# A change to a kernel

A Trainium2 kernel in Tile. Each change is traced through the code before it is run; then its result is given, and at the end why.

## The inputs

From the reference program:

~~~python
D_MODEL = 1024
BATCH = 1
SEQ = 512
DEPTH = 2
CTX_LEN = 256
GRID_W = 64
D_MIX = D_MODEL
HEAD_DIM = 64
ATTN_HEADS = D_MIX // 2 // HEAD_DIM
ATTN_KV_HEADS = ATTN_HEADS // 4
ATTN_GROUP = ATTN_HEADS // ATTN_KV_HEADS
WINDOW = 128
ATTN_BLOCK = 128
ROPE_BASE = 10000.0
ROPE_AXIS_DIM = HEAD_DIM // 2
M_HEADS = D_MIX // 4 // HEAD_DIM
M_WIDTH = M_HEADS * HEAD_DIM
M_CHUNK = 64
G_HEADS = D_MIX // 4 // HEAD_DIM
G_WIDTH = G_HEADS * HEAD_DIM
G_CHUNK = 64
GLA_RANK = 16
GLA_TAU = 16.0
D_FF = 4 * D_MODEL
EPS = 1e-6
IN_SPLITS = (ATTN_HEADS * HEAD_DIM, ATTN_KV_HEADS * HEAD_DIM, ATTN_KV_HEADS * HEAD_DIM,
             M_WIDTH, M_WIDTH, M_WIDTH, M_WIDTH, 2 * M_HEADS, 2 * M_HEADS,
             G_WIDTH, G_WIDTH, G_WIDTH, G_WIDTH, 2 * GLA_RANK)
IN_COLS = sum(IN_SPLITS)
kernel_name = 'hymba_style_flow_backbone'
F32 = jnp.float32
_drawn_inputs = setup_inputs
def setup_inputs(seed: int = 0) -> dict:
    key = jax.random.key(seed)
    ks = jax.random.split(key, 20)
    def nrm(k, shape, scale):
        return jax.random.normal(k, shape, F32) * scale
    return {
        'x': nrm(ks[0], (BATCH, SEQ, D_MODEL), 1.0),
        'c': nrm(ks[1], (BATCH, D_MODEL), 1.0),
        'ctx': nrm(ks[2], (BATCH, CTX_LEN, D_MODEL), 1.0),
        'c_ctx': nrm(ks[3], (D_MODEL,), 1.0),
        'w_ada': nrm(ks[4], (DEPTH, D_MODEL, 6 * D_MODEL), 0.5 * D_MODEL ** -0.5),
        'b_ada': nrm(ks[5], (DEPTH, 6 * D_MODEL), 0.02),
        'norm1_g': 1.0 + nrm(ks[6], (DEPTH, D_MODEL), 0.05),
        'norm2_g': 1.0 + nrm(ks[7], (DEPTH, D_MODEL), 0.05),
        'w_in': nrm(ks[8], (DEPTH, D_MODEL, IN_COLS), D_MODEL ** -0.5),
        'attn_sink': nrm(ks[9], (DEPTH, ATTN_HEADS), 0.5),
        'm_i_bias': nrm(ks[10], (DEPTH, 2, M_HEADS), 0.1),
        'm_f_bias': 3.0 + 3.0 * jax.random.uniform(ks[11], (DEPTH, 2, M_HEADS), F32),
        'm_norm_g': 1.0 + nrm(ks[12], (DEPTH, M_WIDTH), 0.05),
        'g_wa2': nrm(ks[13], (DEPTH, 2, GLA_RANK, G_WIDTH), GLA_RANK ** -0.5),
        'g_ba': nrm(ks[14], (DEPTH, 2, G_WIDTH), 0.1),
        'g_norm_g': 1.0 + nrm(ks[15], (DEPTH, G_WIDTH), 0.05),
        'w_out': nrm(ks[16], (DEPTH, D_MIX, D_MODEL), D_MIX ** -0.5),
        'w_mlp1': nrm(ks[17], (DEPTH, D_MODEL, D_FF), D_MODEL ** -0.5),
        'w_mlp2': nrm(ks[18], (DEPTH, D_FF, D_MODEL), D_FF ** -0.5),
        'final_g': 1.0 + nrm(ks[19], (D_MODEL,), 0.05),
    }
def setup_inputs(seed=0):
    import zlib
    import numpy as np
    out = dict(_drawn_inputs(seed))
    spreads = {}
    factors = {'norm1_g': 2.731,
     'attn_sink': 64.0,
     'm_i_bias': 64.0,
     'm_norm_g': 8.0,
     'g_ba': 8.0,
     'g_norm_g': 8.0,
     'norm2_g': 2.782}
    for name, (base, spread) in spreads.items():
        noise = np.random.default_rng([zlib.crc32(name.encode()), seed]).standard_normal(out[name].shape)
        drawn = base * np.exp(spread * noise) if base else spread * noise
        out[name] = __import__('jax').numpy.asarray(drawn.astype(out[name].dtype))
    for name, factor in factors.items():
        out[name] = (out[name] * factor).astype(out[name].dtype)
    return out
~~~

## The kernel

This version passes the check below. Parts that the changes do not touch are left out, as marked.

~~~python
from contextlib import ExitStack
import numpy as np
import concourse.bass as bass
import concourse.tile as tile
from concourse import mybir
from concourse._compat import with_exitstack
F32 = mybir.dt.float32
F32R = mybir.dt.float32r
I32 = mybir.dt.int32
BF16 = mybir.dt.bfloat16
AF = mybir.ActivationFunctionType
ALU = mybir.AluOpType
AX = mybir.AxisListType
PSUM = bass.MemoryType.PSUM
DRAM = bass.MemoryType.DRAM
P = 128
D = 1024
KD = D // P
DEPTH = 2
NCTX = 256
NLAT = 512
T = NCTX + NLAT
NT = T // P
DFF = 4096
HD = 64
EPS = 1e-6
NEG = -1.0e30
CH = 512
GRID_W = 64
W_COLS = {"n1": [(640, 128), (1792, 40), (2832, 32)], "ak": [(512, 128)], "aq0": [(0, 256)], "aq1": [(256, 256)],
          "mk": [(1024, 256)], "mv": [(1280, 256)], "mq": [(768, 256)], "gk": [(2064, 256)], "gv": [(2320, 256)],
          "gq": [(1808, 256)], "mo": [(1536, 256)], "gg": [(2576, 256)]}
W_AT, W_SIZE = {}, 0
# ... lines 34 to 36 left out
LAT, CTX = 0, 1
GROUPS = {CTX: (0, NCTX), LAT: (NCTX, T)}
ORDER = {0: [0, 1, 2, 3, 4, 5], 1: [1, 0, 5, 4, 3, 2]}
NST = 4
NQ = 2
HIP = 3000
NDR = 4
# ... lines 44 to 55 left out
    inv = (10000.0 ** (-np.arange(0, 32, 2, dtype=np.float32) / np.float32(32))).astype(np.float32)
    tok = np.arange(NLAT)
    row = (tok // GRID_W).astype(np.float32)
    col = (tok % GRID_W).astype(np.float32)
    cos = np.zeros((P, NLAT), np.float32)
    sin = np.zeros((P, NLAT), np.float32)
    for p in range(P):
        d = p % HD
        ang = ((row if d < 32 else col) * inv[d % 16]).astype(np.float32)
        cos[p] = np.cos(ang)
        sin[p] = np.sin(ang) * (-1.0 if (d % 32) < 16 else 1.0)
    bam = np.ones((P, 1), np.float32)
    bam[97] = 0.0
    a = [("ident", ident)]
    b = [("mprev", np.where(r >= s, 0.0, NEG)), ("mnext", np.where(r <= s, 0.0, NEG)),
         ("tf", tf), ("tb", tb), ("gf", gf), ("gb", gb), ("gmf", gmf), ("cm", cm), ("cmt", cmt), ("cos", cos), ("sin", sin)]
    def pack(items):
        at, o = {}, 0
        for n, v in items:
            at[n] = (o, v.shape[1])
            o += v.shape[1]
        return at, np.ascontiguousarray(np.concatenate([v for _, v in items], 1).astype(np.float32))
    return pack(a), pack(b)
(AAT, ACONST), (BAT, BCONST) = shape_constants()
class Cols:
    def __init__(self, t, off):
        self.t, self.off = t, off
    def __getitem__(self, key):
        return self.t[key[0], key[1].start - self.off:key[1].stop - self.off]
@with_exitstack
def hybrid_backbone(ctx: ExitStack, tc: tile.TileContext, aconst, front, xt, w_ada, w_in, w_out, w_mlp1, w_mlp2, head_bias,
                    head_gain, decay_w, final_g, bconst, out):
    nc = tc.nc
    V, S, G, TE = nc.vector, nc.scalar, nc.gpsimd, nc.tensor
    dma = nc.sync.dma_start
    S.preload_act_table_set("natural_log_exp_and_others")
    def sbpool(name, bufs=1, **kw):
        return tc.tile_pool(name=name, bufs=bufs, reuse_waits="tile", **kw)
    cp = ctx.enter_context(sbpool("cp"))
    hp = ctx.enter_context(sbpool("hp"))
    wp = ctx.enter_context(sbpool("wp", 2))
    stg = ctx.enter_context(sbpool("stg"))
    pp = ctx.enter_context(tc.tile_pool(name="pp", bufs=1, space=PSUM))
    dp = ctx.enter_context(tc.tile_pool(name="dp", bufs=1, space=DRAM))
    def ps_g(n=512):
        return pp.tile([P, n], F32, tag="g", name="psg", bufs=2)
    def st1(shape, name, dt=F32):
        return stg.tile(shape, dt, tag="st", name=name, bufs=NST)
    def nc1(shape, name, dt=F32):
        return stg.tile(shape, dt, tag="nc", name=name, bufs=4)
    def nx1(shape, name):
        return stg.tile(shape, F32, tag="nx", name=name, bufs=4)
    def pspool(name):
        return tc.tile_pool(name=name, bufs=1, space=PSUM, reuse_waits="tile")
    ps0 = ExitStack()
    pm0 = ps0.enter_context(pspool("pm0"))
    def ps_m(shape):
        return pm0.tile(shape, F32, tag="m", name="psm", bufs=2)
    def ps_m3(shape):
        return pm0.tile(shape, F32, tag="m3", name="psm", bufs=3)
    side_psum = {"pool": pm0}
    def ps_n(n=512):
        return side_psum["pool"].tile([P, n], F32, tag="n", name="psn", bufs=1)
    gcount = [0]
    def ps_w():
        gcount[0] += 1
        if gcount[0] % 5 > 2:
            return ps_g()
        return side_psum["pool"].tile([P, 512], F32, tag="gx", name="psg", bufs=3)
    def ps_a():
        return side_psum["pool"].tile([P, 512], F32, tag="pada", name="psa", bufs=2)
    ac = cp.tile([P, ACONST.shape[1]], F32, name="ac")
    dma(ac, aconst)
    nb = BAT["tf"][0]
    kc = {}
    def CV(n):
        if n in AAT:
            o, w = AAT[n]
            return ac[:, o:o + w]
        o, w = BAT[n]
        return kc["bk"][:, o - nb:o - nb + w]
    ident = CV("ident")
    cst = cp.tile([P, 1], F32, name="cst")
    V.memset(cst, 1.0)
    one_c = cst
    prms = cp.tile([P, DEPTH * 64], F32, name="pr")
    prm = [prms[:, l * 64:l * 64 + 64] for l in range(DEPTH)]
    sT = cp.tile([P, KD, 32], F32, name="sT")
    V.memset(sT, 0.0)
    mods = [cp.tile([P, 48, 2], F32, name=f"mods{l}") for l in range(DEPTH)]
    amod = [cp.tile([P, 2, KD, 2], F32, name=f"amod{l}") for l in range(DEPTH)]
    last_load = [None]
    def ada_rows(l, n, pool=None, bufs=None, pf=None):
        pb = (pf or ps_g)()
        ps = pb[:, 0:256]
        raws = []
        for h in range(2):
            raws.append((pool or wq["pool"]).tile([P, 4, 256], F32, tag="raw", name="raw", bufs=bufs or wq["raw"]))
            last_load[0] = dma(raws[h], w_ada[l, n, h]).ins
        sb = wp.tile([P, 256], F32, tag="adas", name="adas", bufs=2)
        with tc.high_priority(2 * HIP):
            for h in (1, 0):
                for g in range(4):
                    TE.matmul(ps[32 * g:32 * g + 32, :], lhsT=sT[:, 4 * h + g, :], rhs=raws[h][:, g, :],
                              start=(h == 1), stop=(h == 0))
            pm = ada_turn(pb)
        if pm is not None:
            ada_cols(pm)
        S.copy(sb, ps)
        held.append((l, n, sb))
    held = []
    def ada_turn(pb):
        if not held:
            return None
        pm = pb[:, 256:512].rearrange("p (j r) -> p j r", j=2)
        for j in range(2):
            TE.transpose(pm[:, j, :], held[0][2][:, j * P:(j + 1) * P], ident)
        return pm
    def ada_cols(pm):
        l, n, sb = held.pop(0)
        md = mods[l][:, n * 2:(n + 1) * 2, :]
        V.tensor_reduce(md, pm.rearrange("p j (g c) -> p j c g", g=4)[:, :, 0:2, :], axis=AX.X, op=ALU.add)
        V.tensor_tensor(md, md, prm[l][:, n * 2:(n + 1) * 2].unsqueeze(2).to_broadcast([P, 2, 2]), op=ALU.add)
        if n % 12 in (4, 5, 6, 7):
            w, d0 = n // 12, n % 12 * 2 - 8
            V.scalar_tensor_tensor(amod[l][:, w, d0:d0 + 2], mods[l][:, n * 2:(n + 1) * 2, :], 1.0,
                                   prm[l][:, 48 + 8 * w + d0:50 + 8 * w + d0].unsqueeze(2).to_broadcast([P, 2, 2]),
                                   op0=ALU.add, op1=ALU.mult)
    def ada(l, units, *a):
        for n in units:
            ada_rows(l, n, *a)
    def split(hi, lo, f):
        S.copy(hi, f)
        V.tensor_tensor(lo, f, hi.bitcast(F32), op=ALU.subtract)
    wq = {}
    def open_w(name, raw):
        wq["cm"] = sbpool(name)
        wq["pool"], wq["raw"] = wq["cm"].__enter__(), raw
    open_w("wq0", 3)
    def in_cols(l, name):
        o, n = W_AT[name]
        return lambda k0: w_in[l, o + k0 * P * n:o + (k0 + 4) * P * n].rearrange("(p k f) -> p k f", p=P, k=4)
    def load_w(src, n, order=(0, 4), pool=None):
        his, los = {}, {}
        for k0 in order:
            raw = wq["pool"].tile([P, 4, n], F32, tag="raw", name="raw", bufs=wq["raw"])
            dma(raw, src(k0))
            his[k0] = (pool or wq["pool"]).tile([P, 4, n], F32R, tag="whi", name="whi", bufs=2 if pool else 3)
            los[k0] = (pool or wq["pool"]).tile([P, 4, n], F32R, tag="wlo", name="wlo", bufs=2 if pool else 3)
            split(his[k0], los[k0], raw)
        return (lambda k, a, b: his[k & 4][:, k % 4, a:b]), (lambda k, a, b: los[k & 4][:, k % 4, a:b])
    def mm3(ps, ah, al, bh, bl, ks=range(KD), more=False):
        kw = {"skip_group_check": True} if more else {}
        for k in ks:
            TE.matmul(ps, lhsT=ah(k), rhs=bh(k), start=k == ks[0] and not more, stop=False, **kw)
            TE.matmul(ps, lhsT=ah(k), rhs=bl(k), start=False, stop=False, **kw)
            TE.matmul(ps, lhsT=al(k), rhs=bh(k), start=False, stop=k == ks[-1], **kw)
    H = [hp.tile([P, KD, T], F32R, tag=f"h{n}", name=f"h{n}") for n in "hl"]
    hh = {g: tuple(t[:, :, a:b] for t in H) for g, (a, b) in GROUPS.items()}
    def hx(t0, t1):
        grp = CTX if t0 < NCTX else LAT
        o = GROUPS[grp][0]
        xh, xl = hh[grp]
        return (lambda k: xh[:, k, t0 - o:t1 - o]), (lambda k: xl[:, k, t0 - o:t1 - o])
    ones = cp.tile([P, P], F32, name="ones")
    V.memset(ones, 1.0)
    def newton(v, new):
        y, t = new("nwy"), new("nwt")
        S.activation(y, v, AF.Ln)
        S.activation(y, y, AF.Exp, scale=-0.5)
        S.activation(t, y, AF.Square)
        V.scalar_tensor_tensor(t, t, -0.5, v, op0=ALU.mult, op1=ALU.mult)
        V.scalar_tensor_tensor(y, t, 1.5, y, op0=ALU.add, op1=ALU.mult)
        return y
    def add_square(acc, X, d, t0, t1):
        if d == 0:
            S.activation(acc[:, t0:t1], X[d][:, t0:t1], AF.Square)
            return
        for a in range(t0, t1, 256):
            sq = st1([P, 256], "sq")
            S.activation(sq, X[d][:, a:a + 256], AF.Square)
            V.tensor_tensor(acc[:, a:a + 256], acc[:, a:a + 256], sq, op=ALU.add)
    def norm_rows(acc, t0, t1, new, ps=None):
        if ps is None:
            ps = ps_n(t1 - t0)
            TE.matmul(ps, lhsT=ones, rhs=acc[:, t0:t1], start=True, stop=True)
        v = new("nv")
        V.tensor_scalar(v, ps, 1.0 / D, EPS, op0=ALU.mult, op1=ALU.add)
        return newton(v, new)
    def norm_apply(l, w, X, rs, t0, t1, d, new):
        n = t1 - t0
        grp = CTX if t0 < NCTX else LAT
        o = t0 - GROUPS[grp][0]
        hi, lo = hh[grp]
# ... lines 250 to 261 left out
    def norm_mod(l, w, X, acc, t0, t1):
        rs = norm_rows(acc, t0, t1, lambda nm: nc1([P, t1 - t0], nm))
        for d in range(KD):
            norm_apply(l, w, X, rs, t0, t1, d, nx1)
    todo = []
    def ada_some(n=1):
        for _ in range(min(n, len(todo))):
            ada(*todo.pop(0))
    def proj_T(l, name, ranges, evict, na=0):
        n = W_AT[name][1]
        hi, lo = load_w(in_cols(l, name), n)
        ada_some(na)
        for m in range(n // P):
            for t0, t1 in ranges:
                xh, xl = hx(t0, t1)
                ps = ps_g()[:, :t1 - t0]
                mm3(ps, lambda k: hi(k, m * P, (m + 1) * P), lambda k: lo(k, m * P, (m + 1) * P), xh, xl)
                evict(ps, m, t0, t1)
    def proj_N(l, name, tiles, evict, na=0):
        n = W_AT[name][1]
        hi, lo = load_w(in_cols(l, name), n)
        ada_some(na)
        for t in tiles:
            xh, xl = hx(t * P, (t + 1) * P)
            ps = ps_g()[:, :n]
            mm3(ps, xh, xl, lambda k: hi(k, 0, n), lambda k: lo(k, 0, n))
            evict(ps, t)
    def log_sigmoid(dst, src, a):
        S.activation(a, src, AF.Abs)
        S.activation(a, a, AF.Exp, scale=-1.0)
        S.activation(a, a, AF.Ln, bias=one_c)
        V.scalar_tensor_tensor(dst, src, 0.0, a, op0=ALU.min, op1=ALU.subtract)
    xdram = dp.tile([KD, P, T], F32, name="xdram")
    adram = [dp.tile([4 * P, T], F32, name=f"adram{l}") for l in range(DEPTH)]
    qdram = [dp.tile([4 * P, T], F32, name=f"qdram{l}") for l in range(DEPTH)]
    gndram = [dp.tile([T, 512], F32, name=f"gndram{l}") for l in range(DEPTH)]
    gqdram = [dp.tile([2 * P, T], F32, name=f"gqdram{l}") for l in range(DEPTH)]
    gtdram = [dp.tile([T, 512], F32, name=f"gtdram{l}") for l in range(DEPTH)]
    mrow = [dp.tile([2, 2, 4, T], F32, name=f"mrow{l}") for l in range(DEPTH)]
    bmask = cp.tile([P, 2, P], BF16, name="bmask")
    def silu_rows(pool, cr):
        ce = pool.tile([16, P], F32, tag="ce", name="ce", bufs=1)
        S.activation(ce, cr, AF.Exp, scale=-1.0)
        V.tensor_scalar(ce, ce, 1.0, None, op0=ALU.add)
        V.reciprocal(ce, ce)
        V.tensor_tensor(ce, ce, cr, op=ALU.mult)
        pc = ps_n(16)
        TE.transpose(pc, ce, ident[0:16, 0:16])
        V.tensor_copy(sT[:, :, 0:2].rearrange("p k j -> p j k"), pc.rearrange("p (j k) -> p j k", j=2))
    def param_rows(rows):
        pt = ps_n(P)
        TE.transpose(pt, rows, ident)
        V.tensor_copy(prms, pt)
    xpool = sbpool("xp", side="right")
    xp = xpool.__enter__()
    X = [xp.tile([P, T], F32, tag=f"x{d}", name=f"x{d}") for d in range(KD)]
    acc = xp.tile([P, T], F32, tag="acc", name="acc")
    NW = 200
    RALL = [(NCTX, T), (0, NCTX)]
    R3 = [(NCTX, NCTX + 256), (NCTX + 256, T), (0, NCTX)]
    all_tiles = [2, 3, 4, 5, 0, 1]
    def n1_rows(pss, w, ks):
        hi, lo = w
        for k in ks:
            for i, t in enumerate(all_tiles):
                xh, xl_ = hx(t * P, (t + 1) * P)
                ps = pss[i // 2][:, i % 2, 0:NW]
                for n, (u, v) in enumerate(((xh(k), hi(k, 0, NW)), (xh(k), lo(k, 0, NW)), (xl_(k), hi(k, 0, NW)))):
                    TE.matmul(ps, lhsT=u, rhs=v, start=(k == 0 and n == 0 and i % 2 == 0),
                              stop=(k == KD - 1 and n == 2 and i % 2 == 1), skip_group_check=True)
    with sbpool("xl", 6) as xl:
        fr = xl.tile([P, 2 * P], F32, tag="fr", name="fr", bufs=1)
# ... lines 334 to 339 left out
        for j in range(4):
            pr = [xl.tile([P, T], F32, tag=f"sq{i}", name="sq", bufs=2) for i in range(2)]
# ... lines 342 to 348 left out
        for t0, t1 in RALL:
            rss[t0] = norm_rows(None, t0, t1, lambda nm: xl.tile([P, t1 - t0], F32, tag=f"{nm}{t0}", name=nm, bufs=1),
                                pss[t0])
        def norm_pair(j):
            for d in (2 * j, 2 * j + 1):
                for t0, t1 in RALL:
                    norm_apply(0, 0, X, rss[t0], t0, t1, d, lambda shape, nm: xl.tile(
                        [P, NLAT], F32, tag=nm, name=nm, bufs=3 if nm == "xn" else 2)[:, 0:shape[1]])
        def n1_pair(j):
            n1_rows(n1ps, n1w, (2 * j, 2 * j + 1))
        for j in range(4):
            ada_rows(0, j, xl, 9, lambda: ps_m([P, 512]))
            ada_rows(0, j + 4, xl, 9, lambda: ps_m([P, 512]))
            if j == 0:
                n1w = load_w(in_cols(0, "n1"), NW)
# ... lines 364 to 371 left out
    bias2 = cp.tile([P, DEPTH * 24], F32, name="bias")
    with tc.issue_after(last_load[0]):
        dma(bias2, head_bias.rearrange("(o n) -> o n", o=1).to_broadcast([P, DEPTH * 24]))
        bst = stg.tile([P, nb], F32, tag="st", name="bst", bufs=NST)
        dma(bst, bconst[:, 0:nb])
    V.tensor_copy(bmask.rearrange("p a r -> p (a r)"), bst)
    SHUF = [(i + 16) % 32 for i in range(32)]
    for l in range(DEPTH):
        last = l == DEPTH - 1
        outr = [(NCTX, T)] if last else RALL
        halves = [(NCTX, NCTX + 256), (NCTX + 256, T)] + ([] if last else [(0, NCTX)])
        out_tiles = list(range(2, NT)) if last else list(range(NT))
        gate_tiles = [t for t in all_tiles if t in out_tiles]
        bs = bias2[:, l * 24:l * 24 + 24]
        kcm = ExitStack()
        kp = kcm.enter_context(sbpool(f"kp{l}"))
        bk = kc["bk"] = kp.tile([P, BCONST.shape[1] - nb], F32, name="bk")
        with tc.issue_after(last_load[0]):
            dma(bk, bconst[:, nb:])
        bident = kp.tile([P, P], BF16, name="bident")
        V.tensor_copy(bident, ident)
        BD = kp.tile([P, 2, 2, 2, 2, 65], F32, name="BD")
        glr = kp.tile([P, NT, 32], F32, name="glr")
        nf = kp.tile([P, NT, 8], F32, name="nf")
        NI = kp.tile([P, NT, 64], F32, name="NI")
        NF = kp.tile([P, NT, 64], F32, name="NF")
# ... lines 398 to 402 left out
        vst = a1.tile([P, NT, 2, 2, 64], F32R, tag="vst", name="vst")
        def ev_n1(ps, t):
            V.tensor_tensor(NI[:, t:t + 2, :].rearrange("p t (d e) -> p t d e", d=2)[:, :, :, 0:4],
                            ps[:, :, 128:136].rearrange("p t (d e) -> p t d e", d=2),
                            bs[:, 8:16].rearrange("p (d e) -> p d e", d=2).unsqueeze(1).to_broadcast([P, 2, 2, 4]), op=ALU.add)
            V.tensor_tensor(nf[:, t:t + 2, :], ps[:, :, 136:144], bs[:, 16:24].unsqueeze(1).to_broadcast([P, 2, 8]), op=ALU.add)
            S.copy(glr[:, t:t + 2, :], ps[:, :, NW - 32:NW])
            split(vst[:, t:t + 2, :, 0, :], vst[:, t:t + 2, :, 1, :], ps[:, :, 0:128].rearrange("p t (k e) -> p t k e", k=2))
        if l:
            n1w = load_w(in_cols(l, "n1"), NW)
            n1ps = []
            for i, t in enumerate(all_tiles):
# ... lines 415 to 418 left out
                for k in range(KD):
                    for n, (u, v) in enumerate(((xh(k), n1w[0](k, 0, NW)), (xh(k), n1w[1](k, 0, NW)), (xl_(k), n1w[0](k, 0, NW)))):
                        TE.matmul(ps, lhsT=u, rhs=v, start=(k == 0 and n == 0 and i % 2 == 0),
                                  stop=(k == KD - 1 and n == 2 and i % 2 == 1), skip_group_check=True)
                if i % 2:
                    ev_n1(n1ps[-1], t - 1)
        else:
            for i in range(3):
                ev_n1(n1ps[i], all_tiles[2 * i])
        with tc.issue_after(last_load[0]):
            for d in range(KD):
                t0 = NCTX if last else 0
                dma(xdram[d, :, t0:T], X[d][:, t0:T])
        xpool.__exit__(None, None, None)
        ps0.close()
        todo[:] = [(l, [u]) for u in range(8, 24)]
        mix = ExitStack()
        mcm = ExitStack()
# ... lines 437 to 439 left out
        def m1(shape, name):
            return gp.tile(shape, F32, tag="m1", name=name, bufs=6)
        def m3(shape, name):
            return mp.tile(shape, F32, tag="m3", name=name, bufs=6)
        def m2(shape, name):
            return gp.tile(shape, F32, tag="m2", name=name, bufs=4)
        def g1(shape, name):
            return gp.tile(shape, F32, tag="g1", name=name, bufs=2)
        def g3(shape, name):
            return gp.tile(shape, F32, tag="g3", name=name, bufs=2)
        def g2(shape, name):
            return gp.tile(shape, F32, tag="g2", name=name, bufs=4)
        def small(pool, shape, name, bufs=2):
            return pool.tile(shape, F32, tag=name, name=name, bufs=bufs)
        def pm1(shape):
            return pq.tile(shape, F32, tag="mg1", name="psm", bufs=1)
        def pm2(shape):
            return pq.tile(shape, F32, tag="mg2", name="psm", bufs=2)
        def pg1(shape):
            return pq.tile(shape, F32, tag="gg1", name="psl", bufs=1)
        def pg2(shape):
            return pq.tile(shape, F32, tag="gg2", name="psl", bufs=2)
        bc = mp.tile([P, 512], F32, tag="bc", name="bc")
        dma(bc, head_gain[l].rearrange("(o n) -> o n", o=1).to_broadcast([P, 512]))
        def rope(raw, scale, o):
            sw = st1([P, 256], "sw")
            V.stream_shuffle(sw, raw, SHUF)
            V.scalar_tensor_tensor(sw, sw, scale, CV("sin")[:, o:o + 256], op0=ALU.mult, op1=ALU.mult)
            V.scalar_tensor_tensor(raw, raw, scale, CV("cos")[:, o:o + 256], op0=ALU.mult, op1=ALU.mult)
            G.tensor_tensor(raw, raw, sw, op=ALU.add)
        kst = [[a1.tile([P, T], F32R, tag="kst", name="kst", bufs=4) for _ in range(2)] for _ in range(2)]
        def pair_split(raw, n, dst0, dst1):
            S.copy(dst0[0:64], raw[0:64])
            V.tensor_tensor(dst0[64:128], raw[0:64], dst0[0:64].bitcast(F32), op=ALU.subtract)
            S.copy(dst1[64:128], raw[64:128])
            V.tensor_tensor(dst1[0:64], raw[64:128], dst1[64:128].bitcast(F32), op=ALU.subtract)
        def ev_k(ps, m, t0, t1):
            n = t1 - t0
            raw = st1([P, 256], "rin")[:, 0:n]
            S.copy(raw, ps)
            if t0 >= NCTX:
                rope(raw, 1.0, t0 - NCTX)
            pair_split(raw, n, kst[0][0][:, t0:t1], kst[1][1][:, t0:t1])
            S.copy(kst[0][1][64:128, t0:t1], raw[0:64])
            V.tensor_tensor(kst[0][1][0:64, t0:t1], raw[0:64], kst[0][0][0:64, t0:t1].bitcast(F32), op=ALU.subtract)
            S.copy(kst[1][0][0:64, t0:t1], raw[64:128])
            V.tensor_tensor(kst[1][0][64:128, t0:t1], raw[64:128], kst[1][1][64:128, t0:t1].bitcast(F32),
                            op=ALU.subtract)
        def ev_q(base):
            def f(ps, m, t0, t1):
                raw = st1([P, 256], "rin")[:, 0:t1 - t0]
                if t0 >= NCTX:
                    S.copy(raw, ps)
                    rope(raw, 0.125, t0 - NCTX)
                else:
                    S.activation(raw, ps, AF.Copy, scale=0.125)
                dma(qdram[l][(base + m) * P:(base + m + 1) * P, t0:t1], raw)
            return f
        GL = mp.tile([P, NT, 512], F32, tag="GL", name="GL")
# ... lines 499 to 510 left out
        def ps_s():
            return pa_.tile([P, 2 * 2 * P], F32, tag="psc", name="psc", bufs=3)
        proj_T(l, "ak", R3, ev_k, 0)
        with tc.high_priority(HIP):
# ... lines 515 to 517 left out
            RC, RB, RM, RW = [m3([64, NT, P], n) for n in ("RC", "RB", "RM", "RW")]
# ... lines 519 to 530 left out
            MP = small(mp, [64, NT], "MP", 1)
            ML = small(mp, [64, NT], "ML", 1)
# ... lines 533 to 552 left out
        for t0 in range(0, NT, 2):
# ... lines 554 to 571 left out
        with tc.high_priority(HIP):
            def a_load(pr):
                qr = a2.tile([P, T], F32, tag="qr", name="qr")
                t0 = NCTX if last else 0
                dma(qr[:, t0:T], qdram[l][pr * P:(pr + 1) * P, t0:T])
                qst = [a2.tile([P, T], F32R, tag="qst", name="qst", bufs=NQ) for _ in range(2)]
                pair_split(qr[:, t0:T], T - t0, qst[0][:, t0:T], qst[1][:, t0:T])
                return qst
            def a_scores(pr, t, qst):
# ... lines 581 to 589 left out
                pc = pa_.tile([P, 2, 2 * P], F32, tag="psc", name="psc", bufs=3)
                sc = []
                for i in range(2):
                    q = qst[i][:, t * P:(t + 1) * P]
                    for b in range(2):
                        TE.matmul(pc[:, i, :], lhsT=q, rhs=kst[kv][b][:, 0:NCTX], start=(b == 0 and i == 0),
                                  stop=(b == 1 and i == 1), skip_group_check=True)
                V.tensor_reduce(mx[:, :, 0], pc, axis=AX.X, op=ALU.max)
                for i in range(2 if nl else 0):
                    q = qst[i][:, t * P:(t + 1) * P]
                    ps = pa_.tile([P, nl * P], F32, tag="psc", name="psc", bufs=3)
# ... lines 601 to 611 left out
                pm = [a2.tile([P, 2, 2 * P], F32, tag="Pmc", name="Pm", bufs=2)]
                for i in range(2):
                    S.activation(pm[0][:, i, :], pc[:, i, :], AF.Exp, bias=nm[:, i:i + 1], accum_out=sm[:, i, 0:1])
                if nl:
                    pm.append(a2.tile([P, 2, 3 * P], F32, tag="Pml", name="Pm", bufs=2)[:, :, 0:nl * P])
# ... lines 617 to 627 left out
            def a_values(pr, t, pm, a, nl):
                parts = [(0, 2, 0)] + ([(1, nl, a)] if nl else [])
                po = pa_.tile([P, 2 * P], F32, tag="pso", name="pso", bufs=1)
                for w, n, j0 in parts:
                    tg = "PTc" if w == 0 else "PTl"
                    PTh = a2.tile([P, 2 + w, 2, P], F32R, tag=tg, name="PTh", bufs=2)[:, 0:n]
                    PTl = a2.tile([P, 2 + w, 2, P], F32R, tag=tg, name="PTl", bufs=2)[:, 0:n]
                    for i in range(2):
                        pt = pa_.tile([P, n, P], F32, tag="ptr", name="ptr", bufs=2)
# ... lines 637 to 639 left out
                    for j in range(n):
                        lv = vst[:, j0 + j, pr // 2].rearrange("p a e -> p (a e)")
                        TE.matmul(po, lhsT=lv, rhs=PTh[:, j].rearrange("p a r -> p (a r)"),
                                  start=(w == 0 and j == 0), stop=False, skip_group_check=True)
                        TE.matmul(po, lhsT=lv, rhs=PTl[:, j].rearrange("p a r -> p (a r)"),
                                  start=False, stop=(w == len(parts) - 1 and j == n - 1), skip_group_check=True)
                ob = a2.tile([64, 256], F32, tag="ob", name="ob", bufs=2)
                S.copy(ob, po[64:128])
                oa = a2.tile([P, P], F32, tag="oa", name="oa", bufs=2)
# ... lines 649 to 668 left out
        mv = mp.tile([P, NT, 4, 65], F32, tag="mv", name="mv")
# ... lines 670 to 675 left out
        with tc.high_priority(HIP):
            def cols_of(R, dst, func):
                pt = ps_g()[:, 0:384].rearrange("p (t e) -> p t e", t=NT)
                for t in range(NT):
                    TE.transpose(pt[:, t, :], R[0:64, t, :], ident[0:64, 0:64])
                S.activation(dst, pt.rearrange("p t (d e) -> p t d e", d=2)[:, :, :, 0:4], func)
            CN = small(mp, [P, NT, 2, 4], "CN", 1)
            WS = small(mp, [P, NT, 2, 4], "WS", 1)
            FL = small(mp, [P, NT, 2, 4], "FL", 1)
# ... lines 685 to 689 left out
            SO = small(mp, [P, 2, 2, NT], "SO", 1)
# ... lines 691 to 696 left out
        def to_gn(o):
            def f(ps, t):
                g = st1([P, 256], "gn")
                S.copy(g, ps)
                dma(gndram[l][t * P:(t + 1) * P, o:o + 256], g)
            return f
        def ev_gq(ps, m, t0, t1):
            g = st1([P, 256], "gqo")[:, 0:t1 - t0]
            S.activation(g, ps, AF.Copy, scale=0.125)
            dma(gqdram[l][m * P:(m + 1) * P, t0:t1], g)
# ... lines 707 to 709 left out
        def gates(name, w, goff, silu):
            def ev(ps, t):
                x, g = st1([P, 256], "gate"), nc1([P, 256], "gls")
                S.copy(x, ps)
                log_sigmoid(g, x, g)
                S.activation(g, g, AF.Exp)
                if silu:
                    V.tensor_tensor(g, g, x, op=ALU.mult)
                G.tensor_tensor(g, g, bc[:, goff:goff + 256], op=ALU.mult)
                dma(gtdram[l][t * P:(t + 1) * P, w * 256:w * 256 + 256], g)
            proj_N(l, name, gate_tiles, ev, 1)
# ... lines 721 to 726 left out
        for t0, t1 in halves:
            grp = CTX if t0 < NCTX else LAT
            o = t0 - GROUPS[grp][0]
            for i in range(4):
# ... lines 731 to 733 left out
        for mp2 in range(4):
            hi, lo = load_w(lambda k0: w_out[l, mp2, k0 // 4], 256, order=(0,))
            for m in (2 * mp2, 2 * mp2 + 1):
                ada_some(int(m in (3,7)))
                for t0, t1 in halves:
                    c, grp = m % 2 * P, CTX if t0 < NCTX else LAT
                    xc = st1([P, t1 - t0], "xc")
                    dma(xc, xdram[m, :, t0:t1])
# ... lines 742 to 748 left out
        def gated(t, hv):
            g, v = g3([P, 8, 64], "g"), small(gp, [P, 8], "hvv")
            dma(g.rearrange("p h e -> p (h e)"), gtdram[l][t * P:(t + 1) * P, :])
            G.tensor_tensor(g, g, hv, op=ALU.mult)
            for w in (0, 4):
                sq = nc1([P, 256], "gsq").rearrange("p (h e) -> p h e", h=4)
                S.activation(sq, hv[:, w:w + 4, :], AF.Square)
                V.tensor_reduce(v[:, w:w + 4], sq, axis=AX.X, op=ALU.add)
            V.tensor_scalar(v, v, 1.0 / HD, EPS, op0=ALU.mult, op1=ALU.add)
            y = newton(v, lambda nm: small(gp, [P, 8], nm))
            V.tensor_tensor(g, g, y.unsqueeze(2).to_broadcast([P, 8, 64]), op=ALU.mult)
            return t, g
        def gated_T(t, g):
            pt = pg1([P, 4, P])
            for q in range(4):
                TE.transpose(pt[:, q, :], g[:, 2 * q:2 * q + 2, :].rearrange("p h e -> p (h e)"), ident)
            grp = CTX if t < 2 else LAT
            o = t * P - GROUPS[grp][0]
            split(hh[grp][0][:, 4:8, o:o + P], hh[grp][1][:, 4:8, o:o + P], pt)
        with tc.high_priority(HIP):
            def m_update(d, t, prev, tn):
# ... lines 770 to 777 left out
                new = Cs[d, tn] = gp.tile([P, 2, 65], F32, tag=f"C{d}", name="C", bufs=NT - 1 if d else 2)
# ... lines 779 to 787 left out
            def spread(d, t):
                for hf in range(2 if t in out_tiles else 0):
                    sl = slice(64 * hf, 64 * hf + 64)
                    S.copy(BD[sl, d, t % 2, :, hf, :], Cs[d, t][sl])
            def m_weights(t):
# ... lines 793 to 803 left out
                for d in range(2):
# ... lines 805 to 810 left out
                    E = m2([P, 2, 2, P], "E")
# ... lines 812 to 817 left out
            def m_carry(t, d):
                Wb = m1([P, 2, P], "Wb")
                for hf in range(2):
                    src = mrow[l][1, d].rearrange("(q a) (t r) -> a t q r", a=2, r=P)[hf, t:t + 1]
                    dma(Wb[64 * hf:64 * hf + 64], src.to_broadcast([64, 2, P]))
                for q in range(2):
                    G.tensor_tensor(Wb[:, q, :], Wb[:, q, :], mq[q][:, t * P:(t + 1) * P], op=ALU.mult)
                if d == 1:
                    spread(1, t)
                return Wb
            def m_out(t, Es, Ws):
                hvs[t] = gp.tile([P, 8, 64], F32, tag="hv", name="hv", bufs=2)
                hv = hvs[t][:, 0:4, :]
                for d in range(2):
# ... lines 832 to 837 left out
                    for h in range(4):
                        TE.matmul(po[:, h, :], lhsT=Es[d][:, h % 2, h // 2, :], rhs=mv[:, t, h, :],
                                  start=(first and h == 0), stop=(h == 3), skip_group_check=True)
                    rd = small(mp, [P, 4], "rd")
                    S.activation(rd, po[:, :, 64], AF.Abs)
# ... lines 843 to 867 left out
            Sb = gp.tile([P, 2, 2, 2, 64], F32, name="Sb")
            G.memset(Sb, 0.0)
            Sall = gp.tile([P, NT, 2, 64], F32, tag="Sall", name="Sall")
            def gla_kT(gkv):
                pk = pg2([P, 2, P])
                for q in range(2):
                    TE.transpose(pk[:, q, :], gkv[:, 0, q * P:(q + 1) * P], ident)
                return pk
            def gla_load(t, want):
                gkv = gp.tile([P, 3, 256], F32, tag="gkv", name="gkv", bufs=2)
                dma(gkv[:, 0:2, :], gndram[l][t * P:(t + 1) * P, :].rearrange("p (a e) -> p a e", a=2))
                if want:
                    dma(gkv[:, 2, :].rearrange("p (q r) -> p q r", q=2),
                        gqdram[l][:, t * P:(t + 1) * P].rearrange("(q p) r -> p q r", p=P))
                return gkv
            def gla_cum(t, d):
                pb = pg1([P, 2, 129])
                for q in range(2):
                    TE.matmul(pb[:, q, :], lhsT=GL[:, t, d * 256 + q * P:d * 256 + (q + 1) * P],
                              rhs=CV("gf" if d == 0 else "gb"), start=True, stop=True, skip_group_check=True)
                return pb
# ... lines 889 to 916 left out
            def gla_back(t):
                gkv = gla_load(t, False)
                return (gkv,) + gla_keys(t, 1, gkv, True)
# ... lines 920 to 936 left out
            def g_stream():
# ... lines 938 to 940 left out
                    cur = nx
                    if j + 1 < NT - 1:
                        nx = gla_back(tn)
                    gla_next(*cur, Sall[:, t] if j else None, Sall[:, tn])
                    yield
                Sf, late = None, []
                nx = gla_front(0)
                for t in range(NT):
                    want = t in out_tiles
                    gkv, qd, kd, me, nk = nx
                    nxt = None
                    if t < NT - 1:
                        nxt = small(gp, [P, 2, 64], "Sf")
                        gla_next(gkv, *nk, Sf, nxt)
                    if want:
                        V.tensor_tensor(kd, kd, gla_kT(gkv).unsqueeze(1).to_broadcast([P, 2, 2, P]), op=ALU.mult)
                        for q in range(2):
                            G.tensor_tensor(qd[:, :, q, :], qd[:, :, q, :],
                                            gkv[:, 2, q * P:(q + 1) * P].unsqueeze(1).to_broadcast([P, 2, P]), op=ALU.mult)
                        A = gp.tile([P, 2, 2, P], F32, tag="A", name="A")
                        pa = [pg2([P, 2, 2, P]) for _ in range(2)]
                        for d in range(2):
                            for q in range(2):
                                for hf in range(2):
                                    sl = slice(64 * hf, 64 * hf + 64)
                                    TE.matmul(pa[hf][:, d, q, :], lhsT=kd[sl, d, q, :], rhs=qd[sl, d, q, :],
                                              start=True, stop=True, skip_group_check=True)
                        mb = [P, 2, P]
                        for hf in range(2):
                            V.tensor_tensor(A[:, hf], pa[hf][:, 0], CV("gmf").unsqueeze(1).to_broadcast(mb), op=ALU.mult)
                            V.copy_predicated(A[:, hf], CV("cm").bitcast(I32).unsqueeze(1).to_broadcast(mb), pa[hf][:, 1])
                    if t + 1 < NT:
                        nx = gla_front(t + 1)
                    for item in late:
                        gated_T(*item)
                    late = []
                    if want:
                        po = pg2([P, 4, 64])
                        first = True
                        for d in range(2):
                            if t == ORDER[d][0]:
                                continue
                            prev = Sf if d == 0 else Sall[:, t]
                            for hf in range(2):
                                sl = slice(64 * hf, 64 * hf + 64)
                                V.tensor_tensor(Sb[sl, d, :, hf, :], prev[sl],
                                                me[sl, d, :, 0:1].to_broadcast([64, 2, 64]), op=ALU.mult)
                            for q in range(2):
                                TE.matmul(po[:, 2 * q:2 * q + 2, :], lhsT=qd[:, d, q, :], rhs=Sb[:, d, q],
                                          start=first, stop=False, skip_group_check=True)
                                first = False
                        for h in range(4):
                            TE.matmul(po[:, h, :], lhsT=A[:, h % 2, h // 2, :],
                                      rhs=gkv[:, 1, h * 64:(h + 1) * 64],
                                      start=False, stop=(h == 3), skip_group_check=True)
                        S.copy(hvs[t][:, 4:8, :], po)
                        late.append(gated(t, hvs[t]))
                    Sf = nxt
                    yield
                for item in late:
                    gated_T(*item)
            streams = [m_stream(), g_stream()]
            while streams:
                streams = [st for st in streams if next(st, streams) is None]
        gcm.close()
        kcm.close()
        mcm.close()
        mix.close()
        ps0 = ExitStack()
        side_psum["pool"] = ps0.enter_context(pspool(f"px{l}"))
        xpool = sbpool(f"xp{l}", side="right")
        xp = xpool.__enter__()
        t0 = NCTX if last else 0
        X = [Cols(xp.tile([P, T - t0], F32, tag=f"x{d}", name=f"x{d}"), t0) for d in range(KD)]
        acc = Cols(xp.tile([P, T - t0], F32, tag="acc", name="acc"), t0)
        for d in range(KD):
            dma(X[d][:, t0:T], xdram[d, :, t0:T])
        def resid(ps, kind, m, t0, t1, sqp):
            grp = CTX if t0 < NCTX else LAT
            V.scalar_tensor_tensor(X[m][:, t0:t1], ps, mods[l][:, kind + m, grp:grp + 1], X[m][:, t0:t1],
                                   op0=ALU.mult, op1=ALU.add)
            if sqp is not None:
                add_square(acc, X, m, t0, t1)
        def ordered(ms, final):
            if not final:
                return [(m, r) for m in ms for r in outr]
            rr = halves[2:] + halves[:2] if final == 2 else halves
            return [(m, r) for r in rr for m in ms]
        def pieces(load, wx):
            for m2 in range(2):
                yield [load(m2, None)], [2 * m2, 2 * m2 + 1]
            yield [load(2, None), load(3, wx)], [4, 5, 6, 7]
        def ada_one(pool=None):
            if todo:
                ada(*todo.pop(0), pool, pool and 2, ps_a)
                if not todo or len(todo) == 8 and not last:
                    ada_cols(ada_turn(ps_a()))
        with sbpool(f"ol{l}", 2, side="right") as ol:
            todo += [] if last else [(l + 1, [u]) for u in range(8)]
            for ws, ms in pieces(lambda m2, wx: load_w(lambda k0: w_out[l, m2, k0 // 4], 256, (4,), wx), ol):
                for m, (t0, t1) in ordered(ms, {0: 2, 4: 1}.get(ms[0], 0)):
                    if (m, t0) in ((0, NCTX), (1, NCTX), (2, NCTX), (3, NCTX), (5, NCTX)):
                        ada_one(ol)
                    (hi, lo), c = ws[(m - ms[0]) // 2], m % 2 * P
                    xh, xl_ = hx(t0, t1)
                    ps = ps_w()[:, :t1 - t0]
                    mm3(ps, lambda k: hi(k, c, c + P), lambda k: lo(k, c, c + P), xh, xl_, range(4, 8))
                    resid(ps, 16, m, t0, t1, ol)
                    if m == KD - 1:
                        norm_mod(l, 1, X, acc, t0, t1)
        fos = {}
        def final_tiles(t0, t1, part):
            if not part:
                fos["g"] = fn.tile([P, D], F32, name="fg")
                fos["one"] = fn.tile([P, 1], F32, name="fones")
                dma(fos["g"], final_g.rearrange("(o n) -> o n", o=1).to_broadcast([P, D]))
                V.memset(fos["one"], 1.0)
            for t in range(t0 // P, t1 // P):
                if not part:
                    fos[t] = fn.tile([P, D], F32, tag="fo", name="fo", bufs=4)
                else:
                    pv = ps_n()[:, 0:1]
                    TE.matmul(pv, lhsT=acc[:, t * P:(t + 1) * P], rhs=fos["one"], start=True, stop=True)
                    v = fn.tile([P, 1], F32, tag="fv", name="fv", bufs=2)
                    V.tensor_scalar(v, pv, 1.0 / D, EPS, op0=ALU.mult, op1=ALU.add)
                    y = newton(v, lambda nm: fn.tile([P, 1], F32, tag=nm, name=nm, bufs=2))
                ot = fos[t]
                ps = ps_a().rearrange("p (d t) -> p d t", d=4)
                for dd in range(4):
                    TE.transpose(ps[:, dd, :], X[4 * part + dd][:, t * P:(t + 1) * P], ident)
                pf = ps.rearrange("p d t -> p (d t)")
                if not part:
                    V.tensor_tensor(ot[:, 0:512], pf, fos["g"][:, 0:512], op=ALU.mult)
                else:
                    S.activation(ot[:, 0:512], ot[:, 0:512], AF.Copy, scale=y)
                    dma(out[0, (t - 2) * P:(t - 1) * P, 0:512], ot[:, 0:512])
                    V.scalar_tensor_tensor(ot[:, 512:], pf, y, fos["g"][:, 512:], op0=ALU.mult, op1=ALU.mult)
                    dma(out[0, (t - 2) * P:(t - 1) * P, 512:], ot[:, 512:])
        ut0 = NCTX if last else 0
        n2 = (T - ut0) // 2
        b0, b1 = slice(ut0, ut0 + n2), slice(ut0 + n2, T)
        wq["cm"].__exit__(None, None, None)
        tqm = ExitStack()
        if not last:
            tq = tqm.enter_context(sbpool(f"tq{l}"))
        open_w(f"wm{l}", 6 if last else 4)
        def blk(f):
            hi, lo = [wq["pool"].tile([P, 4, P], F32R, tag=f"wb{n}", name=nm, bufs=8 if last else 6) for n, nm in ((0, "whi"), (1, "wlo"))]
            split(hi, lo, f)
            return hi, lo
        def load_p(src):
            raw = wq["pool"].tile([P, 4, 256], F32, tag="raw", name="raw", bufs=wq["raw"])
            dma(raw, src)
            return raw
        def load_2(c0):
            return [load_p(w_mlp1[l, c0 // 256, i]) for i in range(2)]
        def f32(a):
            return a.bitcast(F32)
        with sbpool(f"u{l}") as up:
            if last:
                tq = tqm.enter_context(sbpool(f"tq{l}"))
            tmp = lambda nm: tq.tile([P, n2], F32, tag="tmp", name=nm, bufs=10 if last else 5)
            Tq = [[tq.tile([P, 4, n2], F32R, tag=f"t{i}{n}", name=f"t{i}{n}") for n in "hl"] for i in (1, 2, 3)]
            hv4 = [t.rearrange("p (j two) t -> p two j t", two=2) for t in H]
            B11, B21, B12, B22 = [[h[:, o, :, b] for h in hv4] for b in (b0, b1) for o in (0, 1)]
            Tq.append(B12)
            def token_sums(j):
                (e1h, e1l), (o1h, o1l), (e2h, e2l), (o2h, o2l) = [[f32(h[:, j, :]) for h in B] for B in (B11, B21, B12, B22)]
                t1, t2, t3, t4, y = [tmp(n) for n in ("t1", "t2", "t3", "t4", "ty")]
                G.tensor_tensor(t1, e2h, e1h, op=ALU.subtract)
                V.tensor_tensor(y, e2l, e1l, op=ALU.subtract)
                V.tensor_tensor(t1, t1, y, op=ALU.add)
                split(Tq[0][0][:, j, :], Tq[0][1][:, j, :], t1)
                G.tensor_tensor(t3, o2h, e2h, op=ALU.subtract)
                V.tensor_tensor(y, o2l, e2l, op=ALU.subtract)
                V.tensor_tensor(t3, t3, y, op=ALU.add)
                split(Tq[2][0][:, j, :], Tq[2][1][:, j, :], t3)
                V.tensor_tensor(t2, o2h, t1, op=ALU.subtract)
                V.tensor_tensor(t2, t2, o2l, op=ALU.add)
                split(Tq[1][0][:, j, :], Tq[1][1][:, j, :], t2)
                V.tensor_tensor(t4, o1h, t2, op=ALU.subtract)
                V.tensor_tensor(t4, t4, o1l, op=ALU.add)
                split(Tq[3][0][:, j, :], Tq[3][1][:, j, :], t4)
            def squared_relu(c, uh, ul):
                n = c.shape[-1]
                r, u = [tq.tile([P, n], F32, tag="ru", name=nm, bufs=6 if last else 3) for nm in "ru"]
                S.activation(r, c, AF.Relu)
                S.activation(uh, r, AF.Square)
                G.tensor_tensor(u, r, r, op=ALU.mult)
                V.tensor_tensor(ul, u, f32(uh), op=ALU.subtract)
            def u_tiles():
                return [[up.tile([P, T - ut0], F32R, tag=f"u{n}", name=f"u{n}", bufs=CH // P) for n in "hl"] for _ in range(2)]
            def mlp1_plain(c0, final):
                us, raws = u_tiles(), load_2(c0)
                w = {(i, m): blk(raws[i][:, :, m * P:(m + 1) * P]) for i in range(2) for m in range(2)}
                for m, (t0, t1) in ordered(range(2), final):
                    xh, xl_ = hx(t0, t1)
                    ps = ps_w()[:, :t1 - t0]
                    mm3(ps, lambda k: w[k % 2, m][0][:, k // 2, :], lambda k: w[k % 2, m][1][:, k // 2, :], xh, xl_)
                    squared_relu(ps, *[t[:, t0 - ut0:t1 - ut0] for t in us[m]])
                return us
            def mlp1(c0):
                us, (r1, r2) = u_tiles(), load_2(c0)
                a11, a21, a12, a22 = [r[:, :, m * P:(m + 1) * P] for r in (r1, r2) for m in range(2)]
                def mul(ps, w, b, more=False):
                    mm3(ps, lambda k: w[0][:, k, :], lambda k: w[1][:, k, :], lambda k: b[0][:, k, :], lambda k: b[1][:, k, :],
                        range(4), more)
                def ev(c, m, i):
                    squared_relu(c, *[t[:, i * n2:(i + 1) * n2] for t in us[m]])
# ... lines 1150 to 1160 left out
                W = ps_w()[:, :n2]
# ... lines 1162 to 1178 left out
            for ch in range(DFF // CH):
# ... lines 1180 to 1182 left out
                for m2 in range(CH // 256):
                    ada_one()
                    c0 = ch * CH + m2 * 256
                    uu += mlp1(c0) if ch else mlp1_plain(c0, m2 == 0)
                for m2 in range(4):
                    if not fin and m2 == 1:
                        ada_one()
                    raw = load_p(w_mlp2[l, ch, m2])
                    ws = {2 * m2 + i: blk(raw[:, :, i * P:(i + 1) * P]) for i in range(2)}
                    if fin and m2 == 2:
                        keep = ws
                        continue
                    if fin and m2 == 3:
                        ws.update(keep)
                    for m, (t0, t1) in ordered(sorted(ws), len(ws) == 4):
                        hi, lo = ws[m]
                        ps = ps_w()[:, :t1 - t0]
                        mm3(ps, lambda k: hi[:, k, :], lambda k: lo[:, k, :], lambda k: uu[k][0][:, t0 - ut0:t1 - ut0],
                            lambda k: uu[k][1][:, t0 - ut0:t1 - ut0], range(4))
                        resid(ps, 40, m, t0, t1, True if fin else None)
                        if fin and m == KD - 1:
                            if last:
                                final_tiles(t0, t1, 1)
                            else:
                                norm_mod(l + 1, 0, X, acc, t0, t1)
                    if ch == 0:
                        token_sums(m2)
                    if fin and last and m2 == 1:
                        tqm.close()
                        fn = uts.enter_context(sbpool("fin"))
                        final_tiles(NCTX, T, 0)
                uts.close()
        wq["cm"].__exit__(None, None, None)
        tqm.close()
        if not last:
            open_w(f"wq{l + 1}", 3)
    xpool.__exit__(None, None, None)
    ps0.close()
def row_tiles(w):
    return w.reshape(-1, P, w.shape[-1]).transpose(1, 0, 2)
def lay_out(x, c, ctx, c_ctx, w_ada, b_ada, norm1_g, norm2_g, w_in, attn_sink, m_i_bias, m_f_bias, m_norm_g, g_wa2,
            g_ba, g_norm_g, w_out, w_mlp1, w_mlp2, final_g):
    L = range(DEPTH)
# ... lines 1226 to 1229 left out
    def cols_in_tiles(w, n):
        return w.reshape(DEPTH, 2, 4, P, -1, n).transpose(0, 4, 1, 3, 2, 5)
    def in_pieces(w):
        out = []
        for cols in W_COLS.values():
            m = np.concatenate([w[:, o:o + n] for o, n in cols], 1)
            out += [row_tiles(m[h:h + D // 2]).reshape(-1) for h in (0, D // 2)]
        return np.concatenate(out)
# ... lines 1238 to 1258 left out
def kernel(**inputs):
# ... lines 1260 to 1263 left out
    for name, a in lay_out(**{n: np.asarray(a) for n, a in inputs.items()}).items():
        a = np.ascontiguousarray(a)
        arrays[f"in_{name}_dram"] = a
        args.append(nc.dram_tensor(f"in_{name}_dram", a.shape, mybir.dt.from_np(a.dtype), kind="ExternalInput").ap())
    args.append(nc.dram_tensor("out_0_dram", (1, NLAT, D), F32, kind="ExternalOutput").ap())
    with tile.TileContext(nc, schedule_with_timeline_sim=True) as tc:
        hybrid_backbone(tc, *args)
    r = _run(nc, [arrays], core_ids=[0])
    return r.results[0]["out_0_dram"]
~~~

## The check

Each version is built for the chip and then run in the instruction-level simulator with its race detector on. The run must end, and the outputs must be finite and agree with the reference within bounds. A version can fail by a data race, a semaphore race, a deadlock, NaN or inf, wrong values, a read of memory that it has not written, or a refusal by the build. The simulator fills memory that was never written with NaN and refuses most reads of bytes that still belong to an earlier tile. Tile gives a tile its slot at its first write; tiles of one tag take their slots in the order in which the code first writes them, while other ready work may be reordered; a deadlock over slots is found when the kernel is built. The race detector takes semaphore waits and drains, with what follows from them, as order. Queue order serves between TensorE's matmuls and transposes, except in the row-tile case below; on another engine it does not order a compute instruction's write after an earlier compute instruction's read, whatever the distance. It also counts as data races, when nothing orders them, two engines on one PSUM bank and 32-partition quadrant, reads included; two matmuls from different row tiles of one tiling mode into one bank and quadrant; and two Pool instructions in which different Q7 cores both read or both write the same 16 partitions, the cores being counted from each operand's start partition. A wait on an engine's compute instruction covers its earlier compute instructions. Most reads of SBUF or PSUM bytes last written under another tensor's name are refused, padding included.

## Change 1, to the kernel above

~~~diff
--- before.py
+++ after.py
@@ -145,7 +145,7 @@
     mods = [cp.tile([P, 48, 2], F32, name=f"mods{l}") for l in range(DEPTH)]
     amod = [cp.tile([P, 2, KD, 2], F32, name=f"amod{l}") for l in range(DEPTH)]
     last_load = [None]
-    def ada_rows(l, n, pool=None, bufs=None, pf=None):
+    def ada_rows(l, n, pool=None, bufs=None, pf=None, prio=2 * HIP):
         pb = (pf or ps_g)()
         ps = pb[:, 0:256]
         raws = []
@@ -153,7 +153,7 @@
             raws.append((pool or wq["pool"]).tile([P, 4, 256], F32, tag="raw", name="raw", bufs=bufs or wq["raw"]))
             last_load[0] = dma(raws[h], w_ada[l, n, h]).ins
         sb = wp.tile([P, 256], F32, tag="adas", name="adas", bufs=2)
-        with tc.high_priority(2 * HIP):
+        with tc.high_priority(prio):
             for h in (1, 0):
                 for g in range(4):
                     TE.matmul(ps[32 * g:32 * g + 32, :], lhsT=sT[:, 4 * h + g, :], rhs=raws[h][:, g, :],
@@ -1030,16 +1030,16 @@
             for m2 in range(2):
                 yield [load(m2, None)], [2 * m2, 2 * m2 + 1]
             yield [load(2, None), load(3, wx)], [4, 5, 6, 7]
-        def ada_one(pool=None):
+        def ada_one(pool=None, prio=2 * HIP):
             if todo:
-                ada(*todo.pop(0), pool, pool and 2, ps_a)
+                ada(*todo.pop(0), pool, pool and 2, ps_a, prio)
                 if not todo or len(todo) == 8 and not last:
                     ada_cols(ada_turn(ps_a()))
         with sbpool(f"ol{l}", 2, side="right") as ol:
             todo += [] if last else [(l + 1, [u]) for u in range(8)]
             for ws, ms in pieces(lambda m2, wx: load_w(lambda k0: w_out[l, m2, k0 // 4], 256, (4,), wx), ol):
                 for m, (t0, t1) in ordered(ms, {0: 2, 4: 1}.get(ms[0], 0)):
-                    if (m, t0) in ((0, NCTX), (1, NCTX), (2, NCTX), (3, NCTX), (5, NCTX)):
+                    if len(todo) > (3 if last else 11) and t0 == NCTX:
                         ada_one(ol)
                     (hi, lo), c = ws[(m - ms[0]) // 2], m % 2 * P
                     xh, xl_ = hx(t0, t1)
@@ -1048,6 +1048,8 @@
                     resid(ps, 16, m, t0, t1, ol)
                     if m == KD - 1:
                         norm_mod(l, 1, X, acc, t0, t1)
+            for _ in range(3 if last else 3):
+                ada_one(ol, 0)
         fos = {}
         def final_tiles(t0, t1, part):
             if not part:
~~~

### Trace

1. Hunks in order:
   - `ada_rows` gains `prio=2 * HIP`, a scheduling argument only.
   - `tc.high_priority(prio)` replaces the constant around the eight matmuls and `ada_turn`. It touches PSUM tile `pb` (tag `pada` or others) and the `raw` tiles.
   - `ada_one` gains `prio` and passes it as the sixth positional argument.
   - The tuple test on `(m, t0)` becomes `len(todo) > (3 if last else 11) and t0 == NCTX`. This moves `ada` units, which write `mods` and `amod`.
   - Three calls `ada_one(ol, 0)` are added after the piece loop, still inside `with sbpool(f"ol{l}"...)`.

2. Does the argument chain bind? `ada(l, units, *a)` forwards `(pool, pool and 2, ps_a, prio)` to `ada_rows(l, n, pool, bufs, pf, prio)`. The order matches. The MLP's `ada_one()` gives `None, None, ps_a, 2*HIP`, as before. The start-up call `ada_rows(0, j, xl, 9, lambda: ...)` keeps the default. An offset of 0 reads as no boost; its implementation is not shown, and nothing printed refuses it.

3. How many units remain on entry? `todo` starts with units 8..23. Part of the earlier calls sits in left-out lines. The old code made five calls here, with the flush test `not todo or len(todo) == 8 and not last`. Ten units popped earlier (8..17), leaving 18..23, fits that: 6 entries when last, 14 otherwise. The new thresholds fit the same count.

4. Loop trips, layer 0. `ordered([0,1], 2)` gives (0,0), (1,0), (0,256), (1,256), (0,512), (1,512). At (0,256) the length is 14 > 11, so unit 18 is popped; at (1,256) it is 13, so unit 19. At (2,256) it is 12, so unit 20; then 11 > 11 is false for every later m. Layer 1: the order starts (0,256), (1,256), with lengths 6 and 5, then 4 at (2,256), and 3 stops it. The tail pops 21, 22, 23, leaving 8 or 0, and the flush runs on the third call.

5. Are columns read before they are written? `ada_cols` lags one unit through `held`.
   - Unit 19's rows turn unit 18, and unit 20's rows turn unit 19. So `amod[l][:, 1, 6:8]` (n=19, w=1, d0=6) is written at the third call, before `norm_mod(l, 1, ...)` at m = 7.
   - Units 12..15 (the other norm2 columns, 24..31) and 16..18 are earlier still.
   - `resid(ps, 16, ...)` reads columns 16..23, units 8..11.
   - Units 20..23 give columns 40..47, first read by `resid(ps, 40, ...)` in the MLP. Unit 20 is turned by the tail's first call, and 23 by `ada_cols(ada_turn(ps_a()))`.
   All writes precede their reads in program order, so Tile records the dependencies. If the hidden count were higher, more m visits at t0 = 256 remain before m = 7 and the same threshold would leave 21..23.

6. Can slots deadlock? `raw` in `ol` has 2 slots, one unit: unit 21's loads wait for unit 20's matmuls, whose operands are `sT` and loaded raws. `adas` has 2 slots: 22's copy needs 20's slot, freed by the transposes issued with 21. `pada` has 2: unit 22's bank needs 20's, freed after its copy and reduction. Every wait points backwards.

7. Could a later 2*HIP unit in layer 0's MLP overtake a tail unit at 0? Its `pada` and `adas` first writes follow code order within the tag, so it waits for tail units. The tail units need nothing from it. `held` is empty after the flush, so its `ada_turn` returns None. No cycle appears.

8. Does PSUM sharing change? The copy reads `pb[:, 0:256]` on ScalarE and the reduction reads the upper half on VectorE, in one bank. The Trainium skill says reads by two engines in one bank and quadrant collide. Both views belong to one tile, and Tile serializes such pairs within a tensor. The four matmuls per half write different quadrants with full 128-row operands, hence column tiles and no row tiles. The `start` flags are unchanged.

9. Does `ol` close too soon? The tail is traced inside the `with`, so releases depend on its matmuls, and pools opened later wait per tile. Raw size and `bufs` are unchanged, so the SBUF total does not grow. `last_load[0]`, used at layer 1's `bk` load, still ends as an MLP load of layer 0.

10. The riskiest access is `norm_mod`'s read of `amod` from unit 19. It is closed by unit 20's `ada_cols(pm)` at (2, 256). What remains is the hidden unit count and the zero offset. The arithmetic is unchanged, so a pass is forecast.

Verdict before the run: it passes the check (chance of passing: 88 in 100).

### Result

The version passed the check.

## Why change 1 passed

A near version read memory that it had not written, or went out of bounds:

~~~text
RuntimeError: Attempt to read data for sbuf tensor amod0_85 (id: 12) accessed memory that's uninitialized
~~~

From that version to this one:

~~~diff
--- before.py
+++ after.py
@@ -1040,5 +1040,5 @@
             for ws, ms in pieces(lambda m2, wx: load_w(lambda k0: w_out[l, m2, k0 // 4], 256, (4,), wx), ol):
                 for m, (t0, t1) in ordered(ms, {0: 2, 4: 1}.get(ms[0], 0)):
-                    if len(todo) > (4 if last else 12) and t0 == NCTX:
+                    if len(todo) > (3 if last else 11) and t0 == NCTX:
                         ada_one(ol)
                     (hi, lo), c = ws[(m - ms[0]) // 2], m % 2 * P
@@ -1049,5 +1049,5 @@
                     if m == KD - 1:
                         norm_mod(l, 1, X, acc, t0, t1)
-            for _ in range(4 if last else 4):
+            for _ in range(3 if last else 3):
                 ada_one(ol, 0)
         fos = {}
~~~

The version holds because unit 19's columns reach `amod` before `norm_mod(l, 1, X, acc, t0, t1)` runs. `ada_rows` only appends its rows to `held`; the next call's `ada_cols(pm)` writes them, one unit late.

For unit 19, `n % 12` is 7, so `w` is 1 and `d0` is 6: `amod[l][:, 1, 6:8]`. That write therefore needs unit 20's call.

In layer 0, with 14 entries in `todo`, `len(todo) > (3 if last else 11)` passes three times, at (0, 256), (1, 256) and (2, 256). Unit 20's call falls in the second piece, long before the m = 7 visit calls `norm_mod`. The tail keeps units 21, 22 and 23. Unit 20's own columns, 40 and 41, are first read by `resid(ps, 40, ...)` in the MLP.

The near version's threshold of 12 left units 20 to 23 for its tail of four. Unit 19 then stayed in `held` until after `norm_mod`, and `amod0_85` was read uninitialized. The message names the tensor, not the columns; columns 6 and 7 follow from the code. The deciding rule is the one-unit lag in the code: the consumer stood before the writer in program order, where a dependency tracker has no write to wait for.

On a chip. No chip run of this version is shown, and a pass in the simulator leaves that open.

The trace in hindsight. The forecast was right. Step 5 decided it, with step 4's loop count: it named unit 19's `amod` columns, the third call that writes them, and `norm_mod` as the reader. Step 3's 14 and 6 entries rest on calls in left-out lines. The pass does not fix those counts by itself, and step 5 showed that a larger count would still leave units 21 to 23. The reading of columns 24 to 31 as norm2 columns rests on the left-out part of `norm_apply`. The result settles the doubts over the zero priority offset (the build took it) and over slot cycles in steps 6 and 7 (none arose).

To carry over. When calls to a helper that writes each result one call late are moved past a consumer, count which call writes the last value that consumer reads, and check that this call, not the one that loads it, still comes first.
